# A change to a kernel

A Trainium2 kernel in raw Bass. Each change is traced through the code before it is run; then its result is given, and at the end why.

## The inputs

From the reference program:

~~~python
D_MODEL = 1024
BATCH = 1
SEQ = 256
DEPTH = 2
CHUNK = 64
HEAD_DIM = 64
SB_HEADS = 4
SB_WIDTH = SB_HEADS * HEAD_DIM
SB_BLOCK = 128
POOL_WINDOWS = (2, 4, 8, 16)
N_POOL_GROUPS = len(POOL_WINDOWS)
POOL_GROUP = 64
POOL_WIDTH = N_POOL_GROUPS * POOL_GROUP
SW_Q_HEADS = 8
SW_KV_HEADS = 2
SW_GROUP = SW_Q_HEADS // SW_KV_HEADS
SW_WINDOW = 128
SW_WINDOW_CHUNKS = SW_WINDOW // CHUNK
SW_Q_WIDTH = SW_Q_HEADS * HEAD_DIM
SW_KV_WIDTH = SW_KV_HEADS * HEAD_DIM
ROPE_THETA = 10000.0
IN_SPLITS = (SB_WIDTH, SB_WIDTH, SB_WIDTH, POOL_WIDTH, SW_Q_WIDTH, SW_KV_WIDTH, SW_KV_WIDTH)
IN_COLS = sum(IN_SPLITS)
SPLIT_POINTS = tuple(int(v) for v in np.cumsum(IN_SPLITS)[:-1])
N_BRANCH = 3
D_FF = 2816
N_EXPERTS = 8
TOP_K = 2
D_FF_EXPERT = 3584
MOE_BLOCK = 256
N_DENSE = (DEPTH + 1) // 2
N_MOE = DEPTH // 2
LN_EPS = 1e-5
DEEPNORM_ALPHA = (2 * DEPTH) ** 0.25
DEEPNORM_BETA = (8 * DEPTH) ** -0.25
kernel_name = 'hybrid_streaming_sb_pool_swa_moe_trunk'
~~~

The reference program's inputs, by name, type and shape:

~~~text
x: float32 [1, 256, 1024]
c: float32 [1, 1024]
w_mod_mix: float32 [2, 1024, 3072]
b_mod_mix: float32 [2, 3072]
w_in: float32 [2, 1024, 1792]
w_pool: float32 [2, 4, 64, 64]
pool_scale: float32 [2, 256]
sinks: float32 [2, 8]
w_gate: float32 [2, 1024, 3072]
w_branch_a: float32 [2, 256, 1024]
w_branch_b: float32 [2, 256, 1024]
w_branch_c: float32 [2, 512, 1024]
w_out: float32 [2, 1024, 1024]
ln_mix_g: float32 [2, 1024]
ln_mix_b: float32 [2, 1024]
w_mod_ffn: float32 [2, 1024, 3072]
b_mod_ffn: float32 [2, 3072]
ffn_w1: float32 [1, 1024, 2816]
ffn_w3: float32 [1, 1024, 2816]
ffn_w2: float32 [1, 2816, 1024]
w_router: float32 [1, 1024, 8]
b_router: float32 [1, 8]
exp_w1: float32 [1, 8, 1024, 3584]
exp_w3: float32 [1, 8, 1024, 3584]
exp_w2: float32 [1, 8, 3584, 1024]
ln_ffn_g: float32 [2, 1024]
ln_ffn_b: float32 [2, 1024]
~~~

## The kernel

This version passes the check below. Parts that the changes do not touch are left out, as marked.

~~~python
from contextlib import ExitStack
import numpy as np
import concourse.bass as bass
from concourse import mybir
F32 = mybir.dt.float32
F32R = mybir.dt.float32r
I32 = mybir.dt.int32
ALU = mybir.AluOpType
ACT = mybir.ActivationFunctionType
AX_X = mybir.AxisListType.X
P = 128
D = 1024
KD = D // P
SEQ = 256
TT = SEQ // P
# ... lines 16 to 22 left out
D_FF, D_FFE, EXPERTS = 2816, 3584, 8
# ... lines 24 to 27 left out
BANK = 512
# ... lines 29 to 63 left out
RING, SPLIT = 6, 3
PIECE = 2048
# ... lines 66 to 80 left out
def ffn_stream(width, mods):
    panels = [min(BANK, width - n) for n in range(0, width, BANK)]
# ... lines 83 to 97 left out
        self.pieces = pieces
# ... lines 99 to 105 left out
        self.landed, self.n_split, self.n = landed, n, len(pieces)
        assert n % SPLIT == 0
MOD0 = Stretch(mod_stream())
MIX = Stretch(mix_stream())
DENSE_PANELS, _dense = ffn_stream(D_FF, True)
DENSE = Stretch(_dense)
# ... lines 112 to 114 left out
NP = len(EXPERT_PANELS)
# ... lines 116 to 119 left out
PANEL_PIECES = 6
assert PANEL_PIECES % RING == 0 and PANEL_PIECES % SPLIT == 0
LAYER_PIECES = MIX.n + DENSE.n
LAYER_SPLITS = MIX.n_split + DENSE.n_split
BRANCH_ORDER = [(0, 0), (1, 0), (1, 1), (0, 1), (2, 0), (2, 1)]
HW1, HW3 = 4, 5
# ... lines 126 to 132 left out
    def __init__(self, eng, sem, base=0):
        self.eng, self.sem, self.base, self.n = eng, sem, base, 0
# ... lines 135 to 138 left out
def trunk(nc, I, consts, out):
    with ExitStack() as ctx:
        def sb(name, shape, dt=F32, scope=ctx):
            return scope.enter_context(nc.sbuf_tensor(name, shape, dt))
        def sem(name):
            return ctx.enter_context(nc.semaphore(name))
        w_raw = sb("w_raw", [P, RING, PIECE])
        w_hi = sb("w_hi", [P, SPLIT, PIECE], F32R)
        w_lo = sb("w_lo", [P, SPLIT, PIECE], F32R)
        x = sb("x_sb", [P, TT, D])
        hbuf = sb("hbuf", [P, TT, D])
# ... lines 150 to 184 left out
        h_lo = sb("h_lo", [P, TT, D], F32R, scope=ffn)
# ... lines 186 to 189 left out
        gT_hi = sb("gT_hi", [P, 2, 4, P], F32R, scope=ffn)
        gT_lo = sb("gT_lo", [P, 2, 4, P], F32R, scope=ffn)
# ... lines 192 to 196 left out
        zeros = sb("zeros", [P, BANK], F32R, scope=ffn)
        rt = sb("rt", [P, 8, TT, EXPERTS], scope=ffn)
        rs = sb("rs", [P, 8, TT, 1], scope=ffn)
        posm = sb("posm", [P, TT, EXPERTS + 1], scope=ffn)
# ... lines 201 to 206 stand in the diff
        tri = cst[:, C_TRI:C_TRI + P]
        iota = cst[:, C_IOTA:C_IOTA + SEQ]
        sw_mask = cst[:, C_SWM:C_SWM + P]
        raw_loaded = [sem(f"raw_loaded{i}") for i in range(RING)]
        piece_used = sem("piece_used")
        split_hi = sem("split_hi")
        split_used = sem("split_used")
# ... lines 214 to 220 left out
        c_ready = sem("c_ready")
        out_stored = sem("out_stored")
        var_ready, std_ready = sem("var_ready"), sem("std_ready")
        mod_sent = sem("mod_sent")
        gate_sent, scale_ready, gate1_ready = sem("gate_sent"), sem("scale_ready"), sem("gate1_ready")
        h_ready, hT_sent, hT_hi_ready, hT_lo_ready = sem("h_ready"), sem("hT_sent"), sem("hT_hi_ready"), sem("hT_lo_ready")
        x_ready = sem("x_ready")
        dve_start, dve_mix, dve_ffn, act_mix = sem("dve_start"), sem("dve_mix"), sem("dve_ffn"), sem("act_mix")
        proj_ready, aT_sent, aT_ready = sem("proj_ready"), sem("aT_sent"), sem("aT_ready")
        z_sent, z_ready, softplus_ready, soft_ready = sem("z_sent"), sem("z_ready"), sem("softplus_ready"), sem("soft_ready")
        suffix_sent, logw_ready, expw_ready, w_ready = sem("suffix_sent"), sem("logw_ready"), sem("expw_ready"), sem("w_ready")
        ya_sent, ya_ready = sem("ya_sent"), sem("ya_ready")
        rope_ready, cT_sent, cT_ready = sem("rope_ready"), sem("cT_sent"), sem("cT_ready")
# ... lines 234 to 237 left out
        branch_read, out_sent, y_sent = sem("branch_read"), sem("out_sent"), sem("y_sent")
        yT_hi_ready, yT_lo_ready = sem("yT_hi_ready"), sem("yT_lo_ready")
        merged_ready, mT_sent, mT_hi_ready, mT_lo_ready = sem("merged_ready"), sem("mT_sent"), sem("mT_hi_ready"), sem("mT_lo_ready")
# ... lines 241 to 258 left out
        def bank(b, n=BANK):
            return ps[:, b, 0:n]
        @block.sync
        def _(sp):
            sp.sem_inc(piece_used, RING)
            sp.sem_inc(split_used, SPLIT)
# ... lines 265 to 296 left out
            def stream(stretch, base, layer, expert=None, mod_layer=None, gap=0):
                for i, piece in enumerate(stretch.pieces):
                    before = base - RING + i + 1 + (gap if i < RING // 2 else 0)
                    sp.wait_ge(piece_used, before + RING)
# ... lines 301 to 309 left out
            for layer in range(DEPTH):
# ... lines 311 to 313 left out
                else:
                    moe0 = MOD0.n + LAYER_PIECES + MIX.n
                    sp.wait_ge(piece_used, moe0 + RING)
                    with sp.Fori(0, EXPERTS) as e:
                        stream(EXPERT, e * EXPERT.n + moe0, 1, expert=e)
            for t in range(TT):
                sp.wait_ge(x_ready, 2 * DEPTH + 1 + t)
# ... lines 321 to 323 left out
        def _(gp):
            def fresh_acc(bias_row, n):
                nc.gpsimd.memset(mod_acc[:, :], 0.0).then_inc(acc_zero, 1)
                gp.wait_ge(acc_zero, n + 1)
                gp.dma_start(mod_acc[0:1, :], bias_row).then_inc(acc_ready, 16)
# ... lines 329 to 334 stand in the diff
            gp.wait_ge(piece_used, RING + MODS)
            gp.dma_start(cst[:, C_PAST:], consts[:, C_PAST:]).then_inc(tables_loaded, 16)
            for layer in range(DEPTH):
                gp.wait_ge(gate1_ready, layer * 2 + 1)
                gp.dma_start(sinks[:, :], I["sinks"][bass.ds(layer, 1), :].rearrange("a h -> (a h)").partition_broadcast(P)).then_inc(small_loaded, 16)
                gp.dma_start(pool_scale[:, :], I["pool_scale"][bass.ds(layer, 1), :].rearrange("a (k p) -> p (a k)", p=P),
                             allow_slow_non_contiguous=True).then_inc(small_loaded, 16)
                for par in range(2):
                    gp.dma_start(w_pool[par * HD:(par + 1) * HD, :, :],
                                 I["w_pool"][bass.ds(layer, 1)].rearrange("a (k r) c e -> c r (a k) e", r=2)[:, par],
                                 ).then_inc(small_loaded, 16)
                gp.wait_ge(gate_sent, layer * 2 + 1)
                gp.sem_inc(acc_free, 1)
                fresh_acc(I["b_mod_ffn"][bass.ds(layer, 1), :], layer * 2 + 1)
# ... lines 349 to 359 stand in the diff
                    nc.gpsimd.memset(zeros[:, :].bitcast(F32), 0.0).then_inc(zeros_set, 1)
                    for b in range(2):
                        gp.wait_ge(gathered_lo[b], EXPERTS)
                    ln_rows(I["ln_ffn_g"][1], I["ln_ffn_b"][1])
        @block.scalar
        def _(act):
            A = nc.scalar.activation
            def round_piece(stretch, i, load_base, split_base):
                j = stretch.split_no[i]
                act.wait_ge(raw_loaded[i % RING], load_base[i % RING] + stretch.loads[i])
                act.wait_ge(split_used, split_base + j + 1)
                nc.scalar.copy(w_hi[:, j % SPLIT, :], w_raw[:, i % RING, :]).then_inc(split_hi, 1)
# ... lines 372 to 380 left out
            def root(n, t):
                act.wait_ge(var_ready, n)
                A(std[:, t:t + 1], veps[:, t:t + 1], ACT.Sqrt).then_inc(std_ready, 1)
            def one_plus_scale(sub, free):
                act.wait_ge(mod_sent, sub + 1)
# ... lines 386 to 388 left out
            def one_plus_gate(sub, held):
                act.wait_ge(gate_sent, sub + 1)
                for c in range(2):
                    ins = A(gate1[:, c * BANK:(c + 1) * BANK], bank(held + 2 + c), ACT.Identity, bias=1.0)
                ins.then_inc(gate1_ready, 1)
            def round_h(sub, t, held):
                for c in range(2):
                    act.wait_ge(hT_sent, sub * 4 + 2 * t + c + 1)
# ... lines 397 to 412 stand in the diff
            for t in range(TT):
                root(t + 1, t)
            one_plus_scale(0, 4)
            round_h(0, 0, 0)
            round_piece(MIX, 0, MOD0.landed, 0)
            round_piece(MIX, 1, MOD0.landed, 0)
            round_piece(MIX, 2, MOD0.landed, 0)
            one_plus_gate(0, 0)
            round_h(0, 1, 0)
            for layer in range(DEPTH):
                sbase = layer * LAYER_SPLITS
                chain = Chain(act, act_mix, layer * ACT_MIX_STEPS)
                def used(j):
                    act.wait_ge(split_used, sbase + j + 1 + SPLIT)
# ... lines 427 to 430 left out
                def probs_T(t):
                    act.wait_ge(pT_sent, layer * 2 + t + 1)
                    A(probT[:, :, :], ps[:, 4:6, :].rearrange("p b (i q) -> p (b i) q", q=P), ACT.Copy).then_inc(pT_ready, 1)
                def yc_out(t):
                    act.wait_ge(yc_sent, layer * 2 + t + 1)
                    A(yT[:, 4:8, t * P:(t + 1) * P], bank(6).rearrange("p (i q) -> p i q", q=P), ACT.Copy).then_inc(yc_ready, 1)
                def after(j):
                    if j in (1, 3, 5):
                        used(j)
                        n = j // 2
                        for t in range(TT):
                            A(proj[:, t, n * BANK:(n + 1) * BANK], bank(2 * t + n % 2), ACT.Copy).then_inc(proj_ready, 1)
# ... lines 443 to 447 left out
                    if j == 5:
                        act.wait_ge(z_sent, layer + 1)
                        A(z[:, 0:1024], ps[:, 4:6, :].rearrange("p b q -> p (b q)"), ACT.Copy)
                        A(z[:, 1024:1536].rearrange("p (b q) -> p b q", b=2), ps[:, 6:8, 0:256], ACT.Copy).then_inc(z_ready, 1)
                        act.wait_ge(z_ready, layer + 1)
                        chain.step(A(soft, z[:, :], ACT.Abs))
                    if j == 6:
                        used(j)
                        for t in range(TT):
# ... lines 457 to 459 left out
                            A(proj[:, t, VC:PROJ], bank(2 * t + 1)[:, P:2 * P], ACT.Copy).then_inc(proj_ready, 1)
# ... lines 461 to 466 left out
                    if j == 11:
# ... lines 468 to 472 left out
                        A(yT[:, 0:2, :], bank(7).rearrange("p (k q) -> p k q", k=2), ACT.Copy).then_inc(ya_ready, 1)
                    if j == 12:
                        act.wait_ge(pool_sent, layer + 1)
                        A(proj[:, :, QA:KA], bank(7).rearrange("p (k q) -> p k q", k=2), ACT.Copy).then_inc(pooled_ready, 1)
                        A(v_even[0:HD, :], proj[0:HD, 1, VC:PROJ], ACT.Copy)
                        A(v_even[HD:P, :], proj[HD:P, 0, VC:PROJ], ACT.Copy).then_inc(v_ready, 1)
# ... lines 479 to 494 left out
                    if j >= 8 and j % 2 == 0 and j <= 18:
                        used(j)
                        g = (j - 8) // 2
                        for t in range(TT):
                            A(gates[:, t, g * BANK:(g + 1) * BANK], bank(2 * t + g % 2), ACT.Sigmoid).then_inc(gate_ready, 1)
                    if j == 17:
# ... lines 501 to 503 left out
                        A(actT_hi[:, 0:4, :], yT[:, 0:4, :], ACT.Copy).then_inc(yT_hi_ready, 1)
                    if j == 19:
                        act.wait_ge(yc_ready, layer * 2 + 2)
                        A(actT_hi[:, 4:8, :], yT[:, 4:8, :], ACT.Copy).then_inc(yT_hi_ready, 1)
# ... lines 508 to 511 left out
                def merged_T(n):
                    act.wait_ge(mT_sent, layer * 2 + n + 1)
                    A(actT_hi[:, 4 * n:4 * n + 4, :].rearrange("p k (t q) -> p t k q", t=TT),
                      ps[:, 2 - 2 * n:4 - 2 * n, :].rearrange("p t (k q) -> p t k q", k=4), ACT.Copy).then_inc(mT_hi_ready, 1)
# ... lines 516 to 518 left out
                norms(layer * 2 + 1, layer * 8 + 2, 0, 4,
                      lambda i: round_piece(DENSE, i, [layer * layer_loads[s] + MOD0.landed[s] + MIX.landed[s] for s in range(RING)],
                                            sbase + MIX.n_split))
                def panel_events(stretch, panels, split_base, panel0, blocks):
                    first_b = {stretch.split_no[i]: p[1] for i, p in enumerate(stretch.pieces) if p[0] == "B" and p[2] == 0}
                    last = {(p[0], p[1]): stretch.split_no[i] for i, p in enumerate(stretch.pieces) if p[0] != "mod"}
                    last = {v: k for k, v in last.items()}
                    last_turn = stretch.split_no[stretch.pieces.index(("C", len(panels) - 2, last_turn_after(panels)))]
                    def gT_part(p):
# ... lines 528 to 534 stand in the diff
                        if kind == "A":
                            act.wait_ge(split_used, split_base + j + 1 + SPLIT)
                            if p:
                                act.wait_ge(gated_ready, panel0 + p)
                            w = panels[p]
                            for b in range(blocks):
                                ins = A(silu[:, b, 0:w], ps[:, HW1 + 2 * b, 0:w], ACT.Silu)
# ... lines 542 to 551 left out
                else:
                    act.wait_ge(rt_loaded, 32)
                    A(w_rt_hi[:, :, :], w_rt[:, :, :], ACT.Copy).then_inc(rt_hi, 1)
# ... lines 555 to 558 left out
                    A(place[0:EXPERTS, 0, :], ps[0:EXPERTS, ROUTE, 0:SEQ], ACT.Copy).then_inc(logitsT_ready, 1)
# ... lines 560 to 565 left out
                    def gathered_rows(b, n):
                        act.wait_ge(gathered_hi[b], n)
                        A(actT_hi[:, :, b * P:(b + 1) * P],
                          ps[:, 4:6, :].rearrange("p c (k q) -> p (c k) q", q=P), ACT.Copy).then_inc(xg_hi_ready[b], 1)
                    gathered_rows(0, 1)
                    with nc.Fori(0, EXPERTS, engines=[act.engine], hint_back_edge=True, head_slot={act.engine: 0}) as e:
                        count = act.value_load(counts_i[0:1, bass.ds(e, 1)], min_val=0, max_val=SEQ)
                        def expert(blocks, packed=False, few=False):
                            whole = 1 if packed else blocks
                            def round_at(i, loads, done):
                                act.wait_ge(raw_loaded[i % RING], loads + (moe_loads[i % RING] + (i // RING + 1) * 16))
                                act.wait_ge(split_used, done + i + 1)
                                nc.scalar.copy(w_hi[:, i % SPLIT, :], w_raw[:, i % RING, :]).then_inc(split_hi, 1)
                            def gate_of(a_last, done, panel, fold_no, first=False):
                                act.wait_ge(split_used, done + (a_last + 1 + SPLIT))
                                if not first:
                                    act.wait_ge(gated_ready, panel)
                                if packed:
                                    A(fold[:, 0, :], ps[HALF_P:P, HW1 + 2, :], ACT.Copy).then_inc(fold_copied, 1)
# ... lines 585 to 590 left out
                            def fold_up(b_last, done):
                                act.wait_ge(split_used, done + (b_last + 1 + SPLIT))
                                A(fold[:, 1, :], ps[HALF_P:P, HW3 + 2, :], ACT.Copy).then_inc(fold_copied, 1)
# ... lines 594 to 641 left out
                            ahead = (NP - 2) * PANEL_PIECES
# ... lines 643 to 675 left out
        def _(dve):
            TS, TTn, STT, RED = nc.vector.tensor_scalar, nc.vector.tensor_tensor, nc.vector.scalar_tensor_tensor, nc.vector.tensor_reduce
            def rest_of_piece(stretch, i, split_base):
                j = stretch.split_no[i]
                dve.wait_ge(split_hi, split_base + j + 1)
                TTn(w_lo[:, j % SPLIT, :], w_raw[:, i % RING, :], w_hi[:, j % SPLIT, :].bitcast(F32),
                    ALU.subtract).then_inc(piece_used, 1)
            def mod_piece(stretch, i, load_base, piece_base, step_base, acc_no):
# ... lines 684 to 690 left out
                dve.wait_ge(raw_loaded[i % RING], load_base[i % RING] + stretch.loads[i])
                w = w_raw[:, i % RING, :].rearrange("p (k n) -> p k n", k=2)
                previous = max((m for m in range(i) if stretch.pieces[m][0] == "mod"), default=None)
                for m in range(4):
# ... lines 695 to 698 left out
                    if m == 1 and q:
                        dve.wait_ge(piece_used, piece_base + previous + 1 + RING)
# ... lines 701 to 704 left out
                    ins.then_inc(piece_used if m == 3 else mod_step, 1)
# ... lines 706 to 717 left out
            def statistics(chain, src, t):
                for c in range(2):
                    ins = nc.vector.bn_stats(stats[:, t, c, :], src[:, t, c * BANK:(c + 1) * BANK])
                chain.step(ins)
                nc.vector.memset(veps[:, t:t + 1], 0.0)
                chain.step(nc.vector.bn_aggr(mv[:, t, :], stats[:, t, :, :].rearrange("p c s -> p (c s)")))
                TS(veps[:, t:t + 1], mv[:, t, 1:2], EPS, None, ALU.add).then_inc(var_ready, 1)
# ... lines 725 to 729 left out
            def residual(chain, f, t):
                for c, part in enumerate(halves(t)):
                    ins = TTn(part, f(t, c), gate1[:, c * BANK:(c + 1) * BANK], ALU.mult)
                chain.step(ins)
                for c, part in enumerate(halves(t)):
                    ins = STT(part, x[:, t, c * BANK:(c + 1) * BANK], ALPHA, part, ALU.mult, ALU.add)
                chain.step(ins)
# ... lines 737 to 739 left out
            def modulate(chain, t, free):
# ... lines 741 to 743 left out
                for c, part in enumerate(halves(t)):
                    STT(part, part, rstd[:, t:t + 1], bank(free + c), ALU.mult, ALU.add).then_inc(h_ready, 1)
            def rest_of_h(sub, t, held):
                for c in range(2):
                    dve.wait_ge(hT_hi_ready, sub * 4 + 2 * t + c + 1)
# ... lines 749 to 756 stand in the diff
                statistics(chain, hbuf, 0)
                dve.wait_ge(ln_loaded, n_ln)
# ... lines 759 to 778 stand in the diff
            dve.sem_inc(x_ready, 1)
            chain = Chain(dve, dve_start)
            for t in range(TT):
                statistics(chain, x, t)
            dve.sem_inc(added, 4)
# ... lines 784 to 796 left out
            for layer in range(DEPTH):
                sbase = layer * LAYER_SPLITS
# ... lines 799 to 822 left out
                def shift_scores(t):
# ... lines 824 to 832 left out
                    TTn(scores[:, :, :], raw, mx.unsqueeze(2).broadcast_to([P, 8, P]), ALU.subtract).then_inc(sc_ready, 1)
# ... lines 834 to 847 left out
                def after(j):
# ... lines 849 to 877 left out
                    if j == 19:
                        dve.wait_ge(gate_ready, layer * 12 + 12)
                        yT_rest(1)
                        dve.wait_ge(split_used, sbase + 20 + SPLIT)
# ... lines 882 to 886 left out
                    if j == 20:
                        dve.wait_ge(split_used, sbase + 21 + SPLIT)
# ... lines 889 to 893 left out
                    if j in (22, 23):
                        n = j - 22
                        dve.wait_ge(mT_hi_ready, layer * 2 + n + 1)
                        part = (slice(None), slice(4 * n, 4 * n + 4), slice(None))
                        TTn(actT_lo[part].rearrange("p k (t q) -> p t k q", t=TT),
                            ps[:, 2 - 2 * n:4 - 2 * n, :].rearrange("p t (k q) -> p t k q", k=4),
                            actT_hi[part].bitcast(F32).rearrange("p k (t q) -> p t k q", t=TT), ALU.subtract).then_inc(mT_lo_ready, 1)
                    if j in (21, 22):
                        n = j - 21
                        dve.wait_ge(split_used, sbase + j + 1 + SPLIT)
                        gated_branch(n, 2, 2 - 2 * n)
                        for t in range(TT):
                            TTn(hbuf[:, t, n * BANK:(n + 1) * BANK], gate_columns(n, 0, t), gate_columns(n, 2, t), ALU.add).then_inc(merged_ready, 1)
                def yT_rest(c):
                    dve.wait_ge(yT_hi_ready, layer * 2 + c + 1)
# ... lines 909 to 920 stand in the diff
                    last = {(p[0], p[1]): stretch.split_no[i] for i, p in enumerate(stretch.pieces) if p[0] != "mod"}
                    last = {v: k for k, v in last.items()}
                    last_turn = stretch.split_no[stretch.pieces.index(("C", len(panels) - 2, last_turn_after(panels)))]
                    def gT_part(p):
# ... lines 925 to 932 stand in the diff
                        if j in first_b and first_b[j]:
                            gT_part(first_b[j] - 1)
                        w = panels[p]
                        if kind == "B":
                            dve.wait_ge(split_used, split_base + j + 1 + SPLIT)
                            dve.wait_ge(silu_ready, panel0 + p + 1)
                            for b in range(blocks):
                                ins = TTn(gated[:, b, 0:w], silu[:, b, 0:w], ps[:, HW3 + 2 * b, 0:w], ALU.mult)
                            ins.then_inc(gated_ready, 1)
                        if j == last_turn:
                            gT_part(len(panels) - 1)
# ... lines 944 to 954 stand in the diff
                    step = chain.step
                    dve.wait_ge(rt_hi, 1)
                    TTn(w_rt_lo[:, :, :], w_rt[:, :, :], w_rt_hi[:, :, :].bitcast(F32), ALU.subtract).then_inc(rt_lo, 1)
                    dve.wait_ge(hh_ready, 1)
                    for t in range(TT):
                        ins = TTn(h_lo[:, t, :], hbuf[:, t, :], h_hi[:, t, :].bitcast(F32), ALU.subtract)
# ... lines 961 to 977 left out
                    TTn(gap, m2, m1, ALU.subtract).then_inc(gap_ready, 1)
# ... lines 979 to 999 left out
                    moe_panels = len(DENSE_PANELS)
                    def gathered_rows(b, n):
                        dve.wait_ge(gathered_lo[b], n)
                        nc.vector.tensor_copy(actT_lo[:, :, b * P:(b + 1) * P],
                                              ps[:, 6:8, :].rearrange("p c (k q) -> p (c k) q", q=P)).then_inc(xg_lo_ready[b], 1)
# ... lines 1005 to 1010 stand in the diff
                            whole = 1 if packed else blocks
                            def rest_at(i, done):
                                dve.wait_ge(split_hi, done + (i + 1))
                                TTn(w_lo[:, i % SPLIT, :], w_raw[:, i % RING, :], w_hi[:, i % SPLIT, :].bitcast(F32),
                                    ALU.subtract).then_inc(piece_used, 1)
                            def fold_add(m, fold_no):
                                dve.wait_ge(fold_copied, fold_no + (m + 1))
                                TTn(fold[:, m, :], fold[:, m, :], ps[0:HALF_P, (HW1, HW3)[m] + 2, :], ALU.add).then_inc(fold_added, 1)
                            def gate_of(b_last, done, panel, fold_no):
                                if packed:
                                    fold_add(1, fold_no)
                                dve.wait_ge(split_used, done + (b_last + 1 + SPLIT))
# ... lines 1023 to 1043 left out
                            else:
                                dve.sem_inc(xg_lo_ready[1], 1)
                            if not packed:
                                dve.sem_inc(fold_added, FOLDS)
                                dve.sem_inc(packed_ready, 1)
# ... lines 1049 to 1078 left out
                            def tail(last):
# ... lines 1080 to 1083 left out
                                dve.wait_ge(split_used, done0 + (EXPERT.n_split + SPLIT))
# ... lines 1085 to 1090 left out
                                for t in range(TT):
                                    for c in range(2):
                                        dve.wait_ge(scattered, e * 4 + 2 * t + c + 1)
                                        part = yacc[:, t, c * BANK:(c + 1) * BANK]
                                        TTn(part, part, bank(2 * t + c), ALU.add).then_inc(added, 1)
# ... lines 1096 to 1115 left out
                    for t in range(TT):
                        inverse_std(chain, 15 + t, t)
                        layer_norm(chain, t).then_inc(x_ready, 1)
                    assert chain.n == DVE_ROUTE_STEPS, chain.n
        @block.tensor
        def _(pe):
            MM, TR = nc.tensor.matmul, nc.tensor.transpose
            def product(to, hi, lo, w_h, w_l, first, last):
                MM(to, hi, w_h, start=first, stop=False)
                MM(to, hi, w_l, start=False, stop=False)
                return MM(to, lo, w_h, start=False, stop=last)
# ... lines 1127 to 1129 left out
            def split_piece(j, k, n, width):
                at = slice(k * width + n, k * width + n + min(width, BANK))
                return w_hi[:, j % SPLIT, at], w_lo[:, j % SPLIT, at]
            def h_transposed(sub, t, first_bank):
                for c in range(2):
                    pe.wait_ge(h_ready, sub * 4 + 2 * t + c + 1)
# ... lines 1136 to 1138 left out
            def send_modulation(free):
                for q in range(4):
                    ins = MM(bank(free + q), ones, mod_acc[:, q * BANK:(q + 1) * BANK], start=True, stop=True)
                ins.then_inc(mod_sent, 1)
            def open_sublayer(sub, free, held, gate_pieces=None):
                send_modulation(free)
                h_transposed(sub, 0, held)
                if gate_pieces is not None:
                    pe.wait_ge(piece_used, gate_pieces + RING)
                for q in range(2):
                    ins = MM(bank(held + 2 + q), ones, mod_acc[:, (4 + q) * BANK:(5 + q) * BANK], start=True, stop=True)
                ins.then_inc(gate_sent, 1)
            def second_tile(sub, held):
                pe.wait_ge(gate1_ready, sub + 1)
                h_transposed(sub, 1, held + 2)
            def open_tile(sub, t, c):
                pe.wait_ge(hT_hi_ready, sub * 4 + 2 * t + c + 1)
                pe.wait_ge(hT_lo_ready, sub * 4 + 2 * t + c + 1)
# ... lines 1157 to 1159 left out
            pe.wait_ge(piece_used, MOD_SHIFT_SCALE + RING)
            open_sublayer(0, 4, 0, MOD0.n)
            for layer in range(DEPTH):
                pbase = layer * LAYER_PIECES + MOD0.n
                def project(j, n, h, width=BANK, tiles=range(TT)):
# ... lines 1165 to 1169 left out
                    if TT - 1 in tiles:
                        ins.then_inc(split_used, 1)
# ... lines 1172 to 1179 left out
                def suffix_sums():
# ... lines 1181 to 1185 left out
                    MM(bank(6), tri, soft[:, 1024:1536], start=True, stop=True).then_inc(suffix_sent, 1)
# ... lines 1187 to 1243 left out
                def project_out(j, n, h, t):
                    for k in range(4 * h, 4 * h + 4):
                        ins = product(bank(4 + 2 * t + n), *chunk(k, t), *split_piece(j, k % 4, 0, BANK), k == 0, k == KD - 1)
                    return ins
                def merged_T(n):
                    pe.wait_ge(merged_ready, layer * 4 + 2 * n + 2)
                    for t in range(TT):
                        for k in range(4):
                            ins = TR(ps[:, 2 - 2 * n + t, k * P:(k + 1) * P], hbuf[:, t, (4 * n + k) * P:(4 * n + k + 1) * P], ident)
                    ins.then_inc(mT_sent, 1)
# ... lines 1254 to 1287 left out
                        band_values(1)
                for i in range(SPLIT):
                    if i < 2:
                        open_tile(layer * 2, 0, i)
                    pe.wait_ge(piece_used, pbase + i + 1 + RING)
                    project(i, *MIX.pieces[i][1:], tiles=[0])
                    if i == 1:
                        second_tile(layer * 2, 0)
                for i in range(SPLIT):
                    if i < 2:
                        open_tile(layer * 2, 1, i)
                    project(i, *MIX.pieces[i][1:], tiles=[1])
                for i, piece in enumerate(MIX.pieces):
                    if piece[0] == "mod" or i < SPLIT:
                        continue
                    j = MIX.split_no[i]
                    kind, n, h = piece
                    pe.wait_ge(piece_used, pbase + i + 1 + RING)
# ... lines 1306 to 1319 left out
                    elif kind == "branch":
# ... lines 1321 to 1331 left out
                        for br, ks, first_bank, read in groups:
                            if read:
                                pe.wait_ge(branch_read, layer * 6 + read)
                            for t in range(TT):
                                for k in ks:
                                    ins = product(bank(first_bank + t), *chunk(k, t), *split_piece(j, k % 4, 0, BANK), k == ks[0], k == ks[-1])
# ... lines 1338 to 1366 stand in the diff
                    def turn(p):
                        pe.wait_ge(gated_ready, panel0 + p + 1)
                        for b in range(blocks):
                            for c in range(panels[p] // P):
                                ins = TR(ps[:, HW1 + 2 * b, c * P:(c + 1) * P], gated[:, b, c * P:(c + 1) * P], ident)
                        ins.then_inc(gT_sent, 1)
                    def up(j, kind, h, width, b):
                        ks = range(4 * h, 4 * h + 4) if width == BANK else range(KD)
                        for k in ks:
                            ins = product(bank({"A": HW1, "B": HW3}[kind] + 2 * b, width), *chunk(k, b), *split_piece(j, k - ks[0], 0, width),
# ... lines 1377 to 1386 stand in the diff
                        for i in range(SPLIT):
                            if i < 2:
                                open_tile(1, b, i)
                            kind, p, h = stretch.pieces[i]
                            pe.wait_ge(piece_used, piece_base + i + 1 + RING)
                            ins = up(i, kind, h, panels[p], b)
                            if b == blocks - 1:
                                ins.then_inc(split_used, 1)
                            if b == 0 and i == 1:
                                second_tile(1, 4)
                    for i, (kind, p, *rest) in enumerate(stretch.pieces):
                        if kind == "mod" or i < SPLIT:
                            continue
                        j, h = stretch.split_no[i], rest[0]
                        width = panels[p]
                        pe.wait_ge(piece_used, piece_base + i + 1 + RING)
                        if kind in "AB":
# ... lines 1404 to 1407 left out
                            for b in range(blocks):
                                ins = up(j, kind, h, width, b)
                                if b == blocks - 1:
                                    ins.then_inc(split_used, 1)
                                if kind == "B" and h == 0 and p and b == 0:
                                    pe.wait_ge(silu_ready, panel0 + p + 1)
                                    turn(p - 1)
                        else:
# ... lines 1416 to 1430 stand in the diff
                            ins.then_inc(split_used, 1)
                            if p == len(panels) - 2 and h == last_turn_after(panels):
                                turn(p + 1)
                if layer < 1:
                    swiglu(DENSE, DENSE_PANELS, MOD0.n + MIX.n, 0, 2)
                    pe.wait_ge(piece_used, LAYER_PIECES + MOD0.n + RING)
                    open_sublayer(2, 4, 0)
                else:
                    second_tile(3, 4)
                    open_tile(3, 0, 1)
                    open_tile(3, 1, 1)
                    pe.wait_ge(rt_lo, 1)
                    for k in range(KD):
                        ins = product(ps[0:EXPERTS, ROUTE, 0:SEQ], w_rt_hi[:, k, :], w_rt_lo[:, k, :], actT_hi[:, k, :], actT_lo[:, k, :],
# ... lines 1445 to 1472 left out
                    with nc.Fori(0, EXPERTS, engines=[pe.engine], hint_back_edge=True) as e:
                        count = pe.value_load(counts_i[0:1, bass.ds(e, 1)], min_val=0, max_val=SEQ)
                        def expert(blocks, packed=False, few=False):
# ... lines 1476 to 1481 left out
                            else:
                                pe.sem_inc(gathered_hi[1], 1)
                                pe.sem_inc(gathered_lo[1], 1)
# ... lines 1485 to 1494 left out
                            def turn(gates):
                                pe.wait_ge(gated_ready, gates)
                                for b in range(blocks):
                                    n = HALF_P if b and packed else P
                                    for c in range(BANK // P):
                                        ins = TR(ps[:, HW1 + 2 * b, c * P:c * P + n], gated[0:n, b, c * P:(c + 1) * P], ident[0:n, 0:n])
                                ins.then_inc(gT_sent, 1)
                            def up(i, kind, h, done, between=None):
                                pe.wait_ge(piece_used, done + (i + 1 + RING))
# ... lines 1504 to 1515 left out
                            def down(i, h, done, closes=False):
                                pe.wait_ge(piece_used, done + (i + 1 + RING))
                                for b in range(blocks):
                                    for c in range(2):
                                        k = 2 * h + c
                                        for n in range(2):
                                            ins = (packed_product if few else multiply(b))(bank(2 * b + n), gT_hi[:, b, k, :], gT_lo[:, b, k, :], *split_piece(i, c, n * BANK, D),
                                                              False, closes and k == 3)
                                ins.then_inc(split_used, 1)
# ... lines 1525 to 1599 left out
~~~

## The check

Each version is built for the chip and then run in the instruction-level simulator with its race detector on. The run must end, and the outputs must be finite and agree with the reference within bounds. A version can fail by a data race, a semaphore race, a deadlock, NaN or inf, wrong values, a read of memory that it has not written, or a refusal by the build. The simulator fills memory that was never written with NaN and refuses most reads of bytes that still belong to an earlier tile.

## Change 1, to the kernel above

~~~diff
--- before.py
+++ after.py
@@ -201,6 +201,10 @@
         wsel = sb("wsel", [P, TT, EXPERTS + 1], scope=ffn)
         ffn.close()
         ps = ctx.enter_context(nc.psum_tensor("ps", [P, 8, BANK], F32))
+        gT_end_hi, gT_end_lo = (h_lo[:, part, 0:BANK].rearrange("p (b c q) -> p b c q", b=2, q=P) for part in range(2))
+        assert 2 * DENSE_PANELS[-1] == BANK
+        def gT_parts(p, panels):
+            return (gT_end_hi, gT_end_lo) if p == len(panels) - 1 else (gT_hi, gT_lo)
         ident = cst[:, C_IDENT:C_IDENT + P]
         ones = cst[:, C_ONES:C_ONES + P]
         past = cst[:, C_PAST:C_PAST + P]
@@ -329,6 +333,11 @@
             def ln_rows(g, b):
                 gp.dma_start(lnrow[:, 0, :], g.partition_broadcast(P)).then_inc(ln_loaded, 16)
                 gp.dma_start(lnrow[:, 1, :], b.partition_broadcast(P)).then_inc(ln_loaded, 16)
+            def rest_of_first(split_base):
+                for i in range(SPLIT):
+                    gp.wait_ge(split_hi, split_base + i + 1)
+                    nc.gpsimd.tensor_tensor(w_lo[:, i, :], w_raw[:, i, :], w_hi[:, i, :].bitcast(F32),
+                                            ALU.subtract).then_inc(piece_used, 1)
             nc.gpsimd.memset(mod_acc[:, :], 0.0).then_inc(acc_zero, 1)
             gp.dma_start(w_rt[:, :, :], I["w_router"][0].rearrange("(k p) e -> p k e", p=P)).then_inc(rt_loaded, 16)
             gp.dma_start(b_rt[:, :], I["b_router"][0].partition_broadcast(P)).then_inc(rt_loaded, 16)
@@ -349,11 +358,13 @@
                 gp.wait_ge(merged_ready, layer * 4 + 4)
                 ln_rows(I["ln_mix_g"][bass.ds(layer, 1), :].rearrange("a d -> (a d)"),
                         I["ln_mix_b"][bass.ds(layer, 1), :].rearrange("a d -> (a d)"))
+                rest_of_first(layer * LAYER_SPLITS + MIX.n_split)
                 if layer < 1:
                     gp.wait_ge(gate_sent, 2)
                     fresh_acc(I["b_mod_mix"][1:2, :], 2)
                     gp.wait_ge(x_ready, 2)
                     ln_rows(I["ln_ffn_g"][0], I["ln_ffn_b"][0])
+                    rest_of_first(LAYER_SPLITS)
                 else:
                     gp.wait_ge(x_ready, 4)
                     nc.gpsimd.memset(yacc[:, :, :], 0.0).then_inc(yacc_zero, 1)
@@ -397,16 +408,16 @@
                     A(actT_hi[:, 4 * c:4 * c + 4, t * P:(t + 1) * P],
                       bank(held + 2 * t + c).rearrange("p (k q) -> p k q", k=4), ACT.Copy).then_inc(hT_hi_ready, 1)
             def norms(sub, n, free, held, ahead):
+                root(n + 1, 0)
                 ahead(0)
-                root(n + 1, 0)
-                ahead(1)
                 root(n + 2, 0)
                 one_plus_scale(sub, free)
+                round_h(sub, 0, held)
+                ahead(1)
                 root(n + 3, 1)
                 ahead(2)
-                round_h(sub, 0, held)
+                one_plus_gate(sub, held)
                 root(n + 4, 1)
-                one_plus_gate(sub, held)
                 round_h(sub, 1, held)
             act.wait_ge(c_loaded, 16)
             A(c_act[:, :], c_act[:, :], ACT.Silu).then_inc(c_ready, 1)
@@ -528,7 +539,7 @@
                         act.wait_ge(gT_sent, panel0 + p + 1)
                         w = panels[p]
                         for b in range(blocks):
-                            ins = A(gT_hi[:, b, 0:w // P, :], ps[:, HW1 + 2 * b, 0:w].rearrange("p (c q) -> p c q", q=P), ACT.Copy)
+                            ins = A(gT_parts(p, panels)[0][:, b, 0:w // P, :], ps[:, HW1 + 2 * b, 0:w].rearrange("p (c q) -> p c q", q=P), ACT.Copy)
                         ins.then_inc(gT_hi_ready, 1)
                     def after(j):
                         kind, p = last.get(j, ("", 0))
@@ -749,8 +760,7 @@
                     at = (slice(None), slice(4 * c, 4 * c + 4), slice(t * P, (t + 1) * P))
                     TTn(actT_lo[at], bank(held + 2 * t + c).rearrange("p (k q) -> p k q", k=4), actT_hi[at].bitcast(F32),
                         ALU.subtract).then_inc(hT_lo_ready, 1)
-            def norms(chain, sub, n, free, held, f, f_done, n_ln, ahead):
-                ahead(0)
+            def norms(chain, sub, n, free, held, f, f_done, n_ln):
                 dve.wait_ge(gate1_ready, sub)
                 f_done(0)
                 residual(chain, f, 0)
@@ -759,20 +769,18 @@
                 inverse_std(chain, n + 1, 0)
                 chain.step(layer_norm(chain, 0))
                 statistics(chain, x, 0)
-                ahead(1)
-                f_done(1)
-                residual(chain, f, 1)
-                statistics(chain, hbuf, 1)
                 inverse_std(chain, n + 2, 0)
                 dve.wait_ge(scale_ready, sub + 1)
                 modulate(chain, 0, free)
+                f_done(1)
+                residual(chain, f, 1)
+                rest_of_h(sub, 0, held)
+                statistics(chain, hbuf, 1)
                 inverse_std(chain, n + 3, 1)
                 chain.step(layer_norm(chain, 1))
-                rest_of_h(sub, 0, held)
                 statistics(chain, x, 1)
                 inverse_std(chain, n + 4, 1)
                 modulate(chain, 1, free)
-                ahead(2)
                 rest_of_h(sub, 1, held)
                 dve.sem_inc(x_ready, 1)
             dve.wait_ge(x_loaded, 16)
@@ -909,12 +917,14 @@
                     part = (slice(None), slice(4 * c, 4 * c + 4), slice(None))
                     TTn(actT_lo[part], yT[part], actT_hi[part].bitcast(F32), ALU.subtract).then_inc(yT_lo_ready, 1)
                 layer_loads = [MIX.landed[s] + DENSE.landed[s] for s in range(RING)]
+                if layer:
+                    dve.wait_ge(piece_used, LAYER_PIECES + MOD0.n + SPLIT + RING)
                 stream(MIX, [layer * layer_loads[s] + MOD0.landed[s] for s in range(RING)], sbase,
                        layer * LAYER_PIECES + MOD0.n, layer * (6 * MODS) + 3 * MODS, layer * 2 + 1, after)
                 norms(chain, layer * 2 + 1, layer * 8 + 2, 0, 4, lambda t, c: bank(4 + 2 * t + c),
                       lambda t: dve.wait_ge(split_used, sbase + (MIX.n_split + SPLIT)) if t else dve.wait_ge(out_sent, layer + 1),
-                      layer * 64 + 32,
-                      lambda i: rest_of_piece(DENSE, i, sbase + MIX.n_split))
+                      layer * 64 + 32)
+                first_split = layer * LAYER_PIECES + MOD0.n + MIX.n + SPLIT + RING
                 assert chain.n == DVE_MIX_STEPS, chain.n
                 def panel_events(stretch, panels, split_base, panel0, blocks):
                     first_b = {stretch.split_no[i]: p[1] for i, p in enumerate(stretch.pieces) if p[0] == "B" and p[2] == 0}
@@ -925,8 +935,8 @@
                         dve.wait_ge(gT_hi_ready, panel0 + p + 1)
                         w = panels[p]
                         for b in range(blocks):
-                            ins = TTn(gT_lo[:, b, 0:w // P, :], ps[:, HW1 + 2 * b, 0:w].rearrange("p (c q) -> p c q", q=P),
-                                      gT_hi[:, b, 0:w // P, :].bitcast(F32), ALU.subtract)
+                            hi, lo = (part[:, b, 0:w // P, :] for part in gT_parts(p, panels))
+                            ins = TTn(lo, ps[:, HW1 + 2 * b, 0:w].rearrange("p (c q) -> p c q", q=P), hi.bitcast(F32), ALU.subtract)
                         ins.then_inc(gT_lo_ready, 1)
                     def after(j):
                         kind, p = last.get(j, ("", 0))
@@ -944,11 +954,11 @@
                     return after
                 if layer < 1:
                     chain = Chain(dve, dve_ffn, 0)
+                    dve.wait_ge(piece_used, first_split)
                     stream(DENSE, [MOD0.landed[s] + MIX.landed[s] for s in range(RING)], MIX.n_split,
                            MOD0.n + MIX.n, 6 * MODS, 2, panel_events(DENSE, DENSE_PANELS, MIX.n_split, 0, 2))
                     norms(chain, 2, 6, 4, 0, lambda t, c: bank(2 * t + c),
-                          lambda t: dve.wait_ge(split_used, LAYER_SPLITS + SPLIT) if t else dve.wait_ge(y_sent, 1), 64,
-                          lambda i: rest_of_piece(MIX, i, LAYER_SPLITS))
+                          lambda t: dve.wait_ge(split_used, LAYER_SPLITS + SPLIT) if t else dve.wait_ge(y_sent, 1), 64)
                     assert chain.n == DVE_DENSE_STEPS, chain.n
                 else:
                     chain = Chain(dve, dve_ffn, DVE_DENSE_STEPS)
@@ -1005,6 +1015,7 @@
                     pick_tokens(0)
                     gathered_rows(0, 1)
                     dve.wait_ge(yacc_zero, 1)
+                    dve.wait_ge(piece_used, first_split)
                     with nc.Fori(0, EXPERTS, engines=[dve.engine], hint_back_edge=True, head_slot={dve.engine: 0}) as e:
                         count = dve.value_load(counts_i[0:1, bass.ds(e, 1)], min_val=0, max_val=SEQ)
                         def expert(blocks, packed=False, few=False):
@@ -1338,29 +1349,25 @@
                                     if j == 22 and t == 1 and k == 5:
                                         merged_T(0)
                         ins.then_inc(split_used, 1)
-                    elif h == 0:
-                        if n == 0:
-                            pe.wait_ge(mT_hi_ready, layer * 2 + 1)
-                            pe.wait_ge(mT_lo_ready, layer * 2 + 1)
-                        if n == 0:
-                            pe.wait_ge(branch_read, layer * 6 + 4)
+                    elif (n, h) == (0, 0):
+                        pe.wait_ge(mT_hi_ready, layer * 2 + 1)
+                        pe.wait_ge(mT_lo_ready, layer * 2 + 1)
+                        pe.wait_ge(branch_read, layer * 6 + 4)
                         for t in range(TT):
                             ins = project_out(j, n, h, t)
                         ins.then_inc(split_used, 1)
+                        merged_T(1)
+                    elif (n, h) == (1, 0):
+                        project_out(j, n, h, 0)
+                    else:
                         if n == 0:
-                            merged_T(1)
-                    elif n == 0:
-                        continue
-                    else:
-                        pe.wait_ge(mT_hi_ready, layer * 2 + 2)
-                        pe.wait_ge(mT_lo_ready, layer * 2 + 2)
-                        for t in range(TT):
-                            for m in range(2):
-                                ins = project_out(j - 1 + m, m, h, t)
-                                if t == TT - 1:
-                                    ins.then_inc(split_used, 1)
-                            if t == 0:
-                                ins.then_inc(out_sent, 1)
+                            pe.wait_ge(mT_hi_ready, layer * 2 + 2)
+                            pe.wait_ge(mT_lo_ready, layer * 2 + 2)
+                        ins = project_out(j, n, h, 0)
+                        if n == 1:
+                            ins.then_inc(out_sent, 1)
+                            for m, (n, h) in enumerate([(1, 0), (0, 1), (1, 1)]):
+                                project_out(j - 2 + m, n, h, 1).then_inc(split_used, 1)
                     after(j)
                 open_sublayer(layer * 2 + 1, 0, 4)
                 def swiglu(stretch, panels, piece_base, panel0, blocks):
@@ -1377,10 +1384,11 @@
                                           k == 0, k == KD - 1)
                         return ins
                     def down(j, p, h, b):
+                        hi, lo = gT_parts(p, panels)
                         for c in range(2):
                             k = 2 * h + c
                             for n in range(2):
-                                ins = product(bank(2 * b + n), gT_hi[:, b, k, :], gT_lo[:, b, k, :], *split_piece(j, c, n * BANK, D),
+                                ins = product(bank(2 * b + n), hi[:, b, k, :], lo[:, b, k, :], *split_piece(j, c, n * BANK, D),
                                               p == 0 and k == 0, p == len(panels) - 1 and k == panels[p] // P - 1)
                         return ins
                     for b in range(blocks):
@@ -1416,15 +1424,14 @@
                             if h == 0:
                                 pe.wait_ge(gT_hi_ready, panel0 + p + 1)
                                 pe.wait_ge(gT_lo_ready, panel0 + p + 1)
-                            if j == stretch.n_split - 2:
-                                continue
-                            if j == stretch.n_split - 1:
-                                for b in range(blocks):
-                                    ins = down(j - 1, p - 1, 1, b)
-                                    if b == blocks - 1:
-                                        ins.then_inc(split_used, 1)
-                                    ins = down(j, p, h, b)
-                                    ins.then_inc(split_used if b == blocks - 1 else y_sent, 1)
+                            if j >= stretch.n_split - SPLIT:
+                                ins = down(j, p, h, 0)
+                                if j == stretch.n_split - SPLIT:
+                                    turn(p + 1)
+                                if j == stretch.n_split - 1:
+                                    ins.then_inc(y_sent, 1)
+                                    for m, (_, p, h) in enumerate(stretch.pieces[-SPLIT:]):
+                                        down(j - SPLIT + 1 + m, p, h, 1).then_inc(split_used, 1)
                                 continue
                             for b in range(blocks):
                                 ins = down(j, p, h, b)
~~~

### Trace

1. Hunks in order.
 - Allocation: `gT_end_hi`/`gT_end_lo` alias `h_lo[:, 0, 0:512]` and `h_lo[:, 1, 0:512]`; `gT_parts` selects them for the last panel.
 - GpSimd: `rest_of_first` writes `w_lo[0..2]` and increments `piece_used`; it is called twice in layer 0 and once in layer 1.
 - ACT `norms`: new order of `root`, `ahead`, `round_h`, `one_plus_gate`.
 - ACT and DVE `gT_part`: write through `gT_parts`.
 - DVE `norms`: `ahead` removed; `modulate(chain, 0, free)` now stands before `f_done(1)` and `residual(chain, f, 1)`.
 - DVE: waits on `piece_used` before the streams and the expert loop.
 - PE out projection: tile 0 of the last three pieces first, then tile 1; banks 4..7, `out_sent`, `split_used`.
 - PE dense `down`: the same reordering on banks 0..3, with `y_sent`.

2. Alias shape. D_FF is 2816 = 5*512 + 256, so the last panel is 256 and `2 * 256 == BANK` holds. The 512 columns split as b=2, c=2, q=128. `down` on that panel uses h=0, k=0 and 1, both inside c. ACT writes hi before `gT_hi_ready`, DVE writes lo before `gT_lo_ready`, and PE waits on both at h==0. No unwritten read.

3. Why the alias is needed: tile 1 of panel 4 is multiplied after panel 5 has been turned. Panel 4 stays in `gT_hi/gT_lo` and panel 5 goes to `h_lo`, so neither overwrites the other. In layer 0 `h_lo` has no routing use among the printed lines. The scope layout that it shares is left out; no verdict rests on it.

4. Can `piece_used` be met by increments from two engines in either order? The MIX out pieces are (0,0), (1,0), (0,1), (1,1), the last four splits. ACT rounds DENSE 0 after `act.wait_ge(split_used, split_base + j + 1)`, which is MIX.n_split + 1, of which SPLIT=3 is the initial credit: MIX.n_split - 2 pieces used. The last of those is (1,0), and its increment now stands in the tile 1 loop, after PE's `piece_used` wait for (1,1). So DVE's increments up to (1,1) precede the first `split_hi` that GpSimd waits on.

5. The other side: before its next increments DVE waits for `first_split` = MOD0.n + MIX.n + 3 + 6 in layer 0, LAYER_PIECES more in layer 1, and `LAYER_PIECES + MOD0.n + SPLIT + RING` before layer 1's MIX. Each is the count with all three GpSimd pieces in. Increments are therefore in a total order. `w_lo` reuse is covered by the same `split_used` to `split_hi` path. Operands of the GpSimd subtract are all SBUF, so no PSUM access arises.

6. Out projection, PE. (0,0) runs both tiles and increments once. (1,0) and (0,1) run tile 0 only; (1,1) finishes tile 0, increments `out_sent`, then with m=0,1,2 uses slots j-2, j-1, j for (1,0), (0,1), (1,1), each with one increment. The three pieces occupy the three split slots. Rounding (1,1) needs only (0,0) released, which happens at once. Start flags: banks 4 and 6 at (0,0), bank 5 at (1,0) tile 0, bank 7 in the late loop. Each bank receives k=0..7 in order. Sound.

7. Dense end. `stretch.pieces[-SPLIT:]` would be C4 h0, C4 h1, C5 h0. The piece list is left out, but the old special case `down(j - 1, p - 1, 1, b)` fits it. Slots j-2..j match. `turn(p + 1)` comes after C4 h0, and its wait on `gated_ready` does not depend on the deferred releases.

8. Does the ACT/DVE reordering deadlock? ACT in sublayer 1: `root(n+1)`, `ahead(0)`, `root(n+2)`, scale, `round_h(0)`, `ahead(1)`, `root(n+3)`, `ahead(2)`, gate, `root(n+4)`. DVE: std n+1, layer norm, std n+2, scale wait, `modulate(0)`, residual 1, `rest_of_h(0)`, statistics. `rest_of_h(0)` needs `round_h(0)`, which needs PE's transposes, which need `h_ready` from `modulate(0)`. GpSimd's pieces need only `split_hi`. PE's tile 0 and `second_tile` follow from these. No cycle appears.

9. Does moving `modulate(0)` ahead of residual 1 free a bank too early? The call for sublayer 1 has held=4 and `f = bank(4 + 2 * t + c)`. `residual(chain, f, 1)` reads banks 6 and 7 through `ins = TTn(part, f(t, c), gate1[...], ALU.mult)`. PE meanwhile runs `open_sublayer(layer * 2 + 1, 0, 4)`: modulation into banks 0..3, `h_transposed(sub, 0, held)` into banks 4 and 5, then
 `MM(bank(held + 2 + q), ones, mod_acc[...], start=True, stop=True)`, which writes banks 6 and 7.

10. Which wait covers that write? In layer 0, sub=1, PE waits `h_ready` >= 5 and then 6. Those come from the two STT instructions of `modulate(chain, 0, free)`. Before the change `f_done(1)` and `residual(chain, f, 1)` stood ahead of `modulate`, so `h_ready` 6 implied that banks 6 and 7 had been read. Now both reads are issued after the increment to 6. `gate_pieces` is None in this call, so there is no further wait in `open_sublayer`.

11. Could ACT order it? `root(n + 3, 1)` waits on statistics of tile 1 before `one_plus_gate`, so the SBUF buffer `gate1` is protected against residual 1's read. But `gate_sent` is incremented by PE after its matmul; nothing there holds the matmul back. `f_done(1)` waits on `split_used`, which orders PE's earlier product before DVE's read, not DVE's read before PE's next write. Three lines of `h_transposed` are left out; the printed loop waits on `h_ready` alone, and `open_sublayer` and `send_modulation` are printed in full.

12. What results: PE overwrites banks 6 and 7 while DVE may be reading them, or has yet to read. The Trainium skill's PSUM page says a TensorE write and a VectorE read in one bank and quadrant at once raise a collision, and that access must be semaphore-guarded by bank. On a late DVE the residual would also take the gate row in place of the projection.

13. The same pattern repeats at sublayer 2: `f = bank(2 * t + c)` gives banks 2 and 3 for tile 1, and `open_sublayer(2, 4, 0)` writes its gate into `held + 2` = 2 and 3. It repeats again at sublayer 3 with banks 6 and 7.

14. Weighing. The split of `piece_used`, the alias and the PE reordering hold together on the printed lines. The unordered pair is DVE's tile 1 residual read against PE's gate matmul, met first in layer 0 after the mixer. Wrong values are possible from the same pair only on some timing, while the missing order is present on every schedule. The forecast is a data race on PSUM banks 6 and 7.

Verdict before the run: it fails with a data race (chance of passing: 8 in 100).

### Result

The version failed with a data race.

~~~text
PsumBankConflict: PSUM bank conflict (core 0): PE WRITE(ps) and the earlier DVE READ(ps) both use PSUM bank 6, partitions 0-31, and nothing orders them: the earlier instruction is DVE instruction #227 and engine PE is only synchronized with DVE instructions through #226.
Prior Instruction I-2547 : DVE TensorTensor wait:S[split_used]>=30 out=[dt.float32@hbuf_set+1024:[[2048, 128], [1, 512]]] in=[dt.float32@ps_set+3072:[[4096, 128], [1, 512]], dt.float32@gate1_set:[[1024, 128], [1, 512]]] op=AluOpType.mult 
Current Instruction I-5122 :  PE Matmult out=[dt.float32@ps_set+3072:[[4096, 128], [1, 512]]] in=[dt.float32@mod_acc_set+2048:[[3072, 128], [1, 512]], dt.float32@cst_set+128:[[2240, 128], [1, 128]]] start_tensor_calc=True stop_tensor_calc=True tile_size=(128, 128) tile_position=(0, 0) 
~~~

## Trying a fix

Step 10 found it: I-5122 is the PE gate matmul into bank 6, and DVE #227 (I-2547) is the tile 1 residual read; `h_ready` covers only through #226. A PE wait for `var_ready` 4*sub+1 supplies that order, for sublayers 2 and 3 too.

~~~diff
--- before.py
+++ after.py
@@ -1155,4 +1155,5 @@
                 send_modulation(free)
                 h_transposed(sub, 0, held)
+                pe.wait_ge(var_ready, sub * 4 + 1)
                 if gate_pieces is not None:
                     pe.wait_ge(piece_used, gate_pieces + RING)
~~~

The counts n+3 are 5, 9 and 13 for sublayers 1, 2 and 3, each sent by DVE's tile 1 statistics after the residual has read both banks. That statistics call needs the tile 0 transposes, which PE issues before the new wait, and no gate of the same sublayer, so no cycle forms. Sublayer 0 waits for the first statistics only. The remaining risk is a second fault hidden in the shared `piece_used`, the `h_lo` alias or left-out lines. Chance of passing: 80 in 100.

The patched version passed the check.

The pass confirms that the `var_ready` wait orders the gate product; the patched version was not run on a chip. It cures the fault, with somewhat more order than needed: PE also waits for `rest_of_h(sub, 0, held)` and the tile 1 statistics, so the next tile 0 products cannot overlap them. Sublayer 0 needs no such wait. That `h_ready` reaches exactly #226 rests on left-out lines. No sublayer's wait was tested alone.

## Why change 1 failed

The Trainium skill's PSUM page gives the rule: accesses by two engines to one bank and quadrant must be ordered. Before the change, residual 1's reads stood ahead of `modulate(chain, 0, free)`, so its `h_ready` increments implied that both banks had been read.

The failing version could be harmed on a chip too, depending on timing: overlapping accesses give a collision error with wrong reads, and a late DVE would read gate values.

The trace in hindsight. The forecast was right. Steps 9 and 10 decided it, and both hold. Step 4 rested on the order of the last MIX pieces and on where the mod pieces stand, both left out; step 7 rested on the DENSE piece list, which it admitted. Step 11 noted the unprinted lines of `h_transposed`; the message confirms that they hold no ordering that covers the read. Step 13's repeats in sublayers 2 and 3 were not reached by the failing run; the patched version covers them with the same line in `open_sublayer`. The alias, the GpSimd increments and the PE reordering remain in the patched version, so the simulator accepts them.

To carry over. When a consumer's instruction is moved behind one that signals another engine, list every PSUM bank and every buffer whose release that signal had implied, and check that each later write to them by another engine, and in one PSUM bank and quadrant each later access, reads included, is still ordered after the moved read.
